# A change to a kernel

A Trainium2 kernel in raw Bass. Each change is traced through the code before it is run; then its result is given, and at the end why.

## The inputs

From the reference program:

~~~python
D_MODEL = 1024
BATCH = 1
SEQ = 1024
DEPTH = 2
DEC_BATCH = 8
DEC_SEQ = 16
PAST_LEN = 256
CHUNK = 64
QBLOCK = 128
N_GROUPS = 4
GROUP_W = D_MODEL // N_GROUPS
MIX_W = N_GROUPS * GROUP_W
EPS = 1e-6
MLA_H = 4
MLA_DN = 64
MLA_DR = 32
MLA_DV = GROUP_W // MLA_H
MLA_R = 128
ROPE_THETA = 10000.0
DIFF_H = 4
DIFF_DH = GROUP_W // (2 * DIFF_H)
SGU_H = 4
SGU_CHUNK = 128
SGU_DC = GROUP_W // SGU_H
GDN_H = 4
GDN_DK = GROUP_W // GDN_H
GDN_DV = GROUP_W // GDN_H
GDN_CONV = 4
GDN_CHUNK = 64
D_FF = 2816
FFN_CONV = 3
T5_BUCKETS = 32
T5_MAX_DIST = 128
IN_COLS = (MLA_H * (MLA_DN + MLA_DR), MLA_R, MLA_DR,
           2 * DIFF_H * DIFF_DH, 2 * DIFF_H * DIFF_DH, 2 * DIFF_H * DIFF_DH,
           GROUP_W, GROUP_W,
           3 * GROUP_W, GROUP_W, GDN_H, GDN_H)
D_IN = sum(IN_COLS)
kernel_name = 'hybrid_streaming_encoder_step'
~~~

The reference program's inputs, by name, type and shape:

~~~text
x_prompt: float32 [1, 1024, 1024]
x_sample: float32 [8, 16, 1024]
cache_mla_latent: float32 [2, 8, 256, 128]
cache_mla_krope: float32 [2, 8, 256, 32]
cache_diff_k: float32 [2, 8, 256, 4, 2, 32]
cache_diff_v: float32 [2, 8, 256, 4, 64]
state_gdn_conv: float32 [2, 8, 3, 768]
state_gdn_s: float32 [2, 8, 4, 64, 64]
state_ffn_conv: float32 [2, 8, 2, 5632]
t5_table: float32 [32, 4]
final_g: float32 [1024]
norm1_g: float32 [2, 1024]
w_in: float32 [2, 1024, 2856]
mla_lat_g: float32 [2, 128]
mla_w_uk: float32 [2, 128, 4, 64]
mla_w_uv: float32 [2, 128, 4, 64]
diff_lam_q1: float32 [2, 32]
diff_lam_k1: float32 [2, 32]
diff_lam_q2: float32 [2, 32]
diff_lam_k2: float32 [2, 32]
diff_sub_g: float32 [2, 64]
sgu_ln_g: float32 [2, 256]
sgu_ln_b: float32 [2, 256]
sgu_w: float32 [2, 4, 128, 128]
sgu_b: float32 [2, 4, 128]
gdn_conv_w: float32 [2, 4, 768]
gdn_a_log: float32 [2, 4]
gdn_dt_bias: float32 [2, 4]
gdn_norm_g: float32 [2, 64]
w_out: float32 [2, 1024, 1024]
norm2_g: float32 [2, 1024]
ffn_w_up: float32 [2, 1024, 5632]
ffn_conv_w: float32 [2, 3, 5632]
ffn_w_down: float32 [2, 2816, 1024]
~~~

## The kernel

This version passes the check below. Parts that the changes do not touch are left out, as marked.

~~~python
from contextlib import ExitStack, contextmanager
import concourse.bass as bass
from concourse import mybir
F32 = mybir.dt.float32
F32R = mybir.dt.float32r
ALU = mybir.AluOpType
ACT = mybir.ActivationFunctionType
AX_X = mybir.AxisListType.X
P = 128
DEPTH = 2
D_MODEL, SEQ, DEC_BATCH, DEC_SEQ, PAST = 1024, 1024, 8, 16, 256
SAMPLE = DEC_BATCH * DEC_SEQ
TOK = SEQ + SAMPLE
KD = D_MODEL // P
TT = TOK // P
PT_TILES = SEQ // P
NB, BLK = 3, TOK // 3
HEADS, HD = 4, 64
MLA_DN, MLA_DR, MLA_R = 64, 32, 128
D_FF = 2816
# ... lines 21 to 26 stand in the diff
MLA_TILES, DIFF_TILES, SGU_TILES, GDN_TILES = 6, 4, 2, 8
MLA_AT, DIFF_AT, SGU_AT, GDN_AT = 0, 6, 10, 12
IN_TILES = 20
PC = {}
_n = 0
for _name, _w in (("norm1_g", KD), ("norm2_g", KD), ("lat_g", 1), ("sub_g", 1), ("gdn_g", 1), ("lam_init", 1),
                  ("one_minus_lam", 1), ("a_log", HEADS), ("dt_bias", HEADS), ("lam_q1", 32), ("lam_k1", 32),
# ... lines 34 to 39 left out
for _name, _w in (("ident", P), ("head_put", 32), ("flip", P), ("flip16", P), ("upto", P),
# ... lines 41 to 47 left out
for _name, _w in (("sel8", DEC_BATCH * 64), ("other8", P), ("first_half", P), ("second_half", P), ("head_get", 4 * P)):
# ... lines 49 to 51 left out
class Link:
    def __init__(self, eng, sem):
        self.eng, self.sem, self.n = eng, sem, 0
    def __call__(self, ins):
        self.n += 1
        ins.then_inc(self.sem, 1)
# ... lines 58 to 64 left out
def ffn_tiles():
    parts = FF_TILES // 2
    tiles, ups = [], 0
# ... lines 68 to 77 left out
def build(nc, d):
    top = ExitStack()
    with top:
        slab = 212736 // 4
        top.enter_context(nc.sbuf_tensor("slab", [P, slab], F32))
        base = nc.sbuf_base - 4 * slab
        used = {}
        def at(name, shape, byte, dtype=F32):
            used[name] = used.get(name, 0) + 1
            size = 4
            for n in shape[1:]:
                size *= n
            byte = int(byte)
            assert byte % 32 == 0 and byte + size <= 4 * slab, (name, byte, size)
            return nc.alloc_sbuf_tensor_at(name if used[name] == 1 else f"{name}_{used[name]}", shape, dtype,
                                           offset=base + byte)
        def R(rows, more=0):
            return 49152 + int(rows * ROW) // 32 * 32 + more
# ... lines 96 to 120 left out
        o_diff = at("o_diff", [P, 2, TOK], R(16))
        gate_b = at("gdn_gate_back", [P, 2, TOK], R(18))
# ... lines 123 to 131 left out
        o_sgu = at("o_sgu", [P, 2, TOK], R(10))
        ss = at("square_sums", [P, NB, BLK], 8576)
        x_keep = nc.dram_tensor("x_keep", (P, KD, TOK), F32, kind="Internal").ap()
        sgu_keep = nc.dram_tensor("sgu_keep", (P, 2, TOK), F32, kind="Internal").ap()
# ... lines 136 to 141 left out
        s_col = at("s_col", [P, PT_TILES, HEADS], R(35, 2176))
        PS = top.enter_context(nc.psum_tensor("PS", [P, 8, 512], F32))
        keep_names = ("w_in0", "w_in1", "w_hi", "w_lo", "x_moved", "kept_out", "out_done", "y_moved")
        lsem = [top.enter_context(nc.semaphore(n)) for n in keep_names]
        w_loaded, (w_hid, w_lod, x_moved, kept_out, out_done, y_moved) = lsem[0:2], lsem[2:]
        def C(name):
            return cst[:, CC[name][0]:CC[name][1]]
        def G(name, a=0, b=None):
            lo, hi = PC[name]
            return par[:, lo + a:(hi if b is None else lo + b)]
        def K8(name, rows, a=0, b=None):
            lo, hi = C8[name]
            rows = rows if isinstance(rows, slice) else slice(0, rows)
            return cst8[rows, lo + a:(hi if b is None else lo + b)]
# ... lines 156 to 165 left out
        def stage(*names):
            with ExitStack() as st:
                sems = [st.enter_context(nc.semaphore(n)) for n in names]
# ... lines 169 to 192 left out
        def w_load(sp, l, n):
# ... lines 194 to 197 left out
            src, w = w_source(l, n)
# ... lines 199 to 245 left out
        def bank(n, b, r=P):
# ... lines 247 to 252 left out
                def _(act):
                    for b in range(NB):
                        if b >= 2:
                            act.wait_ge(sum_ready, b - 1)
                        act.activation(sq[:, b % 2], x[:, :, b * BLK:(b + 1) * BLK], ACT.Square).then_inc(sq_ready, 1)
                    for b in range(NB):
                        act.wait_ge(recip_done, b + 1)
                        act.sqrt(PS[:, b, 0:BLK], PS[:, b, 0:BLK]).then_inc(root_done, 1)
                @block.tensor
                def _(pe):
                    for b in range(NB):
                        pe.wait_ge(sq_ready, b + 1)
                        for k in range(KD):
                            mm = pe.matmul(PS[:, b, 0:BLK], ones[:, :], sq[:, b % 2, k, :],
                                           start=(k == 0), stop=(k == KD - 1))
                        mm.then_inc(sum_ready, 1)
# ... lines 269 to 301 left out
                    def _(sp):
                        sp.dma_start(par[:, :], d["par"][l]).then_inc(pin, 16)
                        for n in range(WSLOTS):
                            w_load(sp, l, n)
                        sp.dma_start(cst[:, :], d["consts"]).then_inc(pin, 16)
                        sp.dma_start(cst8[:, :], d["consts8"]).then_inc(pin, 16)
                        sp.dma_start(x_keep, x[:, :, :]).then_inc(x_moved, 16)
                        for n in range(WSLOTS, 2 * WSLOTS):
                            w_load(sp, l, n)
                        sp.wait_ge(pin, 48)
                        sp.wait_ge(x_moved, 16)
# ... lines 313 to 330 left out
                def _(pe):
                    for b in range(NB):
                        pe.wait_ge(sqr, b + 1)
                        for k in range(KD):
                            mm = pe.matmul(PS[:, b, 0:BLK], ones[:, :], sq[:, b % 2, k, :],
                                           start=(k == 0), stop=(k == KD - 1))
                        mm.then_inc(smr, 1)
# ... lines 338 to 364 left out
                def _(pool):
                    for u in range(0, len(units), 2):
                        rest(pool, u).then_inc(hl, 1)
                    if first:
                        w_low(pool, 0)
                        w_low(pool, 1)
# ... lines 371 to 383 left out
                def _(sp):
                    sp.dma_start(wsT[:, :, :, :], d["sgu_wT"][l]).then_inc(spar, 16)
                    sp.dma_start(ln[:, :, :], d["sgu_ln"][l]).then_inc(spar, 16)
                    sp.dma_start(sb[:, :, :, :], d["sgu_b"][l]).then_inc(spar, 16)
                    for n in range(SV_AT + 4, MLA_W + 4):
                        w_load(sp, l, n)
                    sp.wait_ge(vnr, TT)
                    sp.dma_start(d["o_sv"][l], sv[:, TT - 1, :]).then_inc(so, 16)
                    sp.wait_ge(so, 16)
# ... lines 393 to 409 left out
                def _(pool):
                    for n in range(SU_AT, MLA_W + 2):
                        w_low(pool, n)
# ... lines 413 to 531 left out
                def _(pool):
                    for n in range(MLA_W + 2, OUT_W + 2):
                        w_low(pool, n)
# ... lines 535 to 615 left out
        def diff_stage(l, bias_p, bias_s):
            own = lambda n: "A"
            halves = at("split_rows", [P, 2, 2, TOK], R(24), F32R)
            with stage("prod_ready", "freed_a", "dv_ready", "dv_freed", "lam_link", "lam_exp", "lam_dot", "bias_in",
# ... lines 620 to 643 left out
                def _(pe):
                    products(pe, DQK_W, DIFF_TILES, ready, {"A": fa}, own)
                    token_products(pe, DV_AT, 256, dvr, dvf)
                @block.gpsimd
                def _(pool):
                    for n in range(DQK_W + 2, GDN_W + 1):
                        w_low(pool, n)
                    stack_copies(pool, 0, kq_in, stacked)
                    w_low(pool, GDN_W + 1)
                @block.scalar
                def _(act):
                    w_high(act, DQK_W + 2)
                    act.wait_ge(ldot, 1)
                    act.activation(lam[:, 42:44], lam[:, 40:42], ACT.Exp).then_inc(lexp, 1)
                    for n in range(DIFF_TILES):
                        for b in range(NB):
                            act.wait_ge(ready, n * NB + b + 1)
                            dst = (dkT if n < 2 else dqT)[:, n % 2, b * BLK:(b + 1) * BLK]
                            act.mul(dst, bank(n, b), 1.0 if n < 2 else 32 ** -0.5).then_inc(fa, 1)
                        w_high(act, DQK_W + 3 + n)
                    act.wait_ge(dvr, TT)
                    w_high(act, GDN_W + 1)
                @block.vector
                def _(dve):
# ... lines 668 to 677 left out
                    for n in range(DIFF_TILES):
                        src = (dkT if n < 2 else dqT)[:, n % 2, :]
                        if n >= 2:
                            dve.wait_ge(kept[n % 2], 256)
                        for b in range(NB):
                            cols = slice(b * BLK, (b + 1) * BLK)
                            dve.wait_ge(fa, n * NB + b + 1)
                            dve.tensor_copy(halves[:, n % 2, 0, cols], src[:, cols]).then_inc(high, 1)
                            dve.wait_ge(high, n * NB + b + 1)
                            ins = dve.tensor_tensor(halves[:, n % 2, 1, cols], src[:, cols],
                                                    halves[:, n % 2, 0, cols].bitcast(F32), ALU.subtract)
                        ins.then_inc(split, 1)
# ... lines 690 to 692 left out
        def expand_stage(kT, val, lat_s):
            with stage("wide_ready", "wide_freed", "turned") as (block, (wready, wfreed, tready)):
                @block.tensor
                def _(pe):
                    for pr in range(2):
                        for c in range(2):
                            pe.matmul(PS[:, 2 * pr + c, :], wuk[:, pr * P:(pr + 1) * P],
                                      latT[:, 512 * c:512 * c + 512], start=True, stop=True).then_inc(wready, 1)
                    for t in range(PT_TILES):
                        if t >= 4 and t % 2 == 0:
                            pe.wait_ge(wfreed, t // 2 - 1)
                        pe.matmul(PS[:, 4 + (t // 2) % 2, 256 * (t % 2):256 * (t % 2) + 256],
                                  latT[:, t * P:(t + 1) * P], wuv[:, :], start=True, stop=True).then_inc(wready, 1)
                    pe.transpose(PS[:, 6, 0:P], latT[:, SM], C("ident")).then_inc(tready, 1)
                @block.scalar
                def _(act):
                    for pr in range(2):
                        for c in range(2):
                            act.wait_ge(wready, 2 * pr + c + 1)
                            for e in range(2):
                                act.copy(kT[0:64, 2 * pr + e, 512 * c:512 * c + 512],
                                         PS[64 * e:64 * e + 64, 2 * pr + c, :])
                @block.vector
                def _(dve):
                    for t in range(0, PT_TILES, 2):
                        dve.wait_ge(wready, 4 + t + 2)
                        dve.tensor_copy(val[:, t:t + 2, :], PS[:, 4 + (t // 2) % 2, :].rearrange(
                            "p (a c) -> p a c", a=2)).then_inc(wfreed, 1)
                    dve.wait_ge(tready, 1)
                    dve.tensor_copy(lat_s[:, :], PS[:, 6, 0:P])
                @block.gpsimd
                def _(pool):
                    for hh in range(HEADS):
                        pool.tensor_copy(kT[64:96, hh, :], krT[64:96, 0:SEQ])
                    for half in range(2):
                        cols = slice(64 * half, 64 * half + 64)
                        pool.memset(qT[96:97, :, 0:SEQ].rearrange("p h (i c) -> p h i c", c=P)[:, :, :, cols],
                                    1.0 - half)
                        pool.memset(kT[96:97, :, :].rearrange("p h (i c) -> p h i c", c=P)[:, :, :, cols],
                                    NEG * half)
        ATT_SEMS = ("s_ready", "max_done", "p_done", "r_ready", "p_scaled", "w_ready", "pt_ready", "pt_done", "av_done",
                    "o_done", "att_link")
        def prompt_attention(block, sems, comps, q_of, k_of, v_of, Pb, PTb, stat, bias, o_out, minus_lam=None):
            s_ready, max_done, p_done, r_ready, p_scaled, w_ready, pt_ready, pt_done, av_done, o_done, lnk = sems
            units = [(i, hh) for i in range(PT_TILES) for hh in range(HEADS)]
            U = len(units)
# ... lines 739 to 783 left out
            def _(dve):
                link = Link(dve, lnk)
                def maxima(v):
                    i, hh = units[v]
                    n = P * (i + 1)
                    for c in range(comps):
                        dve.wait_ge(s_ready, comps * v + c + 1)
                        if bias is not None:
                            w = min(n, 256)
                            near = S(v, c)[:, n - w:n]
                            link(dve.tensor_tensor(near, near, bias(hh)[:, 256 - w:256], ALU.add))
                        dve.tensor_reduce(stat[:, 0, v, c:c + 1], S(v, c)[:, 0:n], AX_X, ALU.max,
                                          negate=True).then_inc(max_done, 1)
                maxima(0)
                for v in range(U):
# ... lines 799 to 808 left out
                    if comps == 2:
                        dve.wait_ge(p_scaled, v + 1)
                        dve.scalar_tensor_tensor(out=Pb[:, v % 2, 0, 0:n], in0=Pb[:, v % 2, 1, 0:n],
                                                 scalar=stat[:, 2, v, 1:2], in1=Pb[:, v % 2, 0, 0:n],
                                                 op0=ALU.mult, op1=ALU.add).then_inc(w_ready, 1)
# ... lines 814 to 818 left out
            def _(act):
                def copy_turned(v):
# ... lines 821 to 824 left out
                    act.copy(PTb[:, v % 2, 0:P * (i + 1)], PTP[:, 0:P * (i + 1)]).then_inc(pt_done, 1)
                def copy_out(i):
                    act.wait_ge(av_done, HEADS * (i + 1))
                    act.copy(o_out[:, :, i * P:(i + 1) * P],
                             PS[:, 6 + i % 2, 0:256].rearrange("p (t q) -> p t q", t=2)).then_inc(o_done, 1)
                for v in range(U):
# ... lines 831 to 838 left out
                    if comps == 2:
                        act.wait_ge(r_ready, v + 1)
                        act.mul(Pb[:, v % 2, 0, 0:n], Pb[:, v % 2, 0, 0:n], stat[:, 2, v, 0:1]).then_inc(p_scaled, 1)
                    if v >= 1:
                        copy_turned(v - 1)
                    if hh == 2 and i >= 1:
# ... lines 845 to 948 stand in the diff
            pad = taps - 1
            return pad + SEQ + DEC_BATCH * (pad + DEC_SEQ), pad + SEQ
        def sample_view(row, taps, off, n):
            w, s0 = conv_rows(taps)
            return row[:, s0:w].rearrange("p (b j) -> p b j", b=DEC_BATCH)[:, :, off:off + n]
        def diff_gdn_stage(l, bias):
            pad = GDN_TAPS - 1
            W, S0 = conv_rows(GDN_TAPS)
            L = W - pad
            Pb = at("diff_P", [P, 2, 2, SEQ], R(24))
            PTb = at("diff_PT", [P, SEQ], R(24, 16384))
            stat = at("diff_stat", [P, 3, PT_TILES * HEADS, 2], R(24, 20480))
# ... lines 961 to 965 left out
            att = [(pair, i, e) for pair in range(2) for i in range(PT_TILES) for e in range(2)]
            U = len(att)
            HALF = U // 2
# ... lines 969 to 975 left out
            def turns(i):
                return [slice(t, min(t + 4, i + 1)) for t in range(0, i + 1, 4)]
# ... lines 978 to 991 left out
            with stage(*names) as (block, sems):
# ... lines 993 to 995 left out
                def _(sp):
# ... lines 997 to 1009 left out
                    def projection():
                        for t in range(ITEMS):
# ... lines 1012 to 1015 left out
                            if j == 0 and 0 <= n < 6:
                                sp.wait_ge(cdone, n + 1)
                                sp.dma_start(y_keep[:, n, 0:SEQ], acc[:, 0:SEQ]).then_inc(acc_kept, 16)
# ... lines 1019 to 1021 left out
                            if j == 0 and 6 <= n < GDN_TILES:
                                sp.wait_ge(fa, (n + 1) * NB)
                                sp.dma_start(gate_keep[:, n - 6, :], row[:, n % 2, 0:TOK]).then_inc(row_kept, 16)
# ... lines 1025 to 1082 left out
                def _(pe):
                    def attention():
# ... lines 1085 to 1098 left out
                        def turn(v, j):
                            ts = turns(att[v][1])[j]
# ... lines 1101 to 1151 left out
                def _(dve):
                    def attention():
                        link = Link(dve, dlnk)
                        def maxima(v):
                            pair, i, e = att[v]
                            n = P * (i + 1)
                            w = min(n, 256)
                            for c in range(2):
                                dve.wait_ge(s_ready, 2 * v + c + 1)
                                near = S(c)[:, n - w:n]
                                link(dve.tensor_tensor(near, near, bias[:, 2 * pair + e, 256 - w:256], ALU.add))
                                dve.tensor_reduce(stat[:, 0, v, c:c + 1], S(c)[:, 0:n], AX_X, ALU.max,
                                                  negate=True).then_inc(max_done, 1)
                        maxima(0)
                        yield True
                        for v in range(U):
                            pair, i, e = att[v]
                            n = P * (i + 1)
                            dve.wait_ge(p_done, 2 * (v + 1))
# ... lines 1171 to 1182 stand in the diff
                        dve.tensor_copy(s_col[:, :, :].rearrange("p i (t e) -> p t i e", e=2),
                                        stat[:, 1, :, 0].rearrange("p (t i e) -> p t i e", t=2, e=2))
                        yield True
                    def projection():
                        link = Link(dve, glnk)
                        for t in range(ITEMS):
                            n, j = divmod(t - 26, TILE_ITEMS)
                            if 0 <= n < 6 and j % 2 == 0 and j // 2 < GDN_TAPS:
                                j //= 2
                                r = row[:, n % 2, :]
                                w = G("gdn_conv", n * GDN_TAPS + j, n * GDN_TAPS + j + 1)
# ... lines 1194 to 1199 left out
                                else:
                                    ins = dve.scalar_tensor_tensor(out=acc[:, 0:L], in0=r[:, j:j + L], scalar=w,
                                                                   in1=acc[:, 0:L], op0=ALU.mult, op1=ALU.add)
                                    if j < GDN_TAPS - 1:
                                        link(ins)
                                    else:
                                        ins.then_inc(cdone, 1)
# ... lines 1207 to 1209 left out
                def _(act):
                    def attention():
                        def copy_turned(v, j):
                            ts = turns(att[v][1])[j]
# ... lines 1214 to 1216 left out
                            act.copy(PTb[:, ts.start * P:ts.stop * P],
                                     PS[:, 4, 0:(ts.stop - ts.start) * P]).then_inc(pt_done, 1)
                        def copy_out(m):
                            pair, i = divmod(m, PT_TILES)
                            act.wait_ge(av_done, 2 * (m + 1))
                            act.copy(d_out[:, pair, i * P:(i + 1) * P], PS[:, 5, 0:P]).then_inc(o_done, 1)
# ... lines 1223 to 1241 left out
                    def projection():
                        for t in range(ITEMS):
# ... lines 1244 to 1247 left out
                            if j == 0 and 0 <= u < GDN_TILES * NB:
                                n, b = divmod(u, NB)
                                src = PS[:, 6 + u % 2, 0:BLK]
# ... lines 1251 to 1255 left out
                                if n >= 6:
                                    act.copy(r[:, b * BLK:(b + 1) * BLK], src).then_inc(fa, 1)
                                elif b < 2:
                                    act.copy(r[:, pad + b * BLK:pad + (b + 1) * BLK], src).then_inc(fa, 1)
# ... lines 1260 to 1267 left out
        def gdn_mix_stage(l):
            order = [0, 2, 1, 3]
            LAG = 3
# ... lines 1271 to 1273 left out
            LT = at("decay_gap", [P, HEADS, P], R(22, 2624))
# ... lines 1275 to 1297 left out
            with stage(*names) as (block, sems):
                (s0_in, zeroed, v_zero, g_wide_ready, decay_ready, decay_done, dec_ready, ec_ready, er_done, gap_arg, gap_exp,
                 gap_masked, kv_ready, kb_ready, qd_ready, kbT_ready, kbT_done, gk_ready, nt0_done, qk_done, n0_ready,
                 n0_done, nt_ready, nt_done, n_ready, n_done, inc_ready, sol_done, wT_ready, wT_done, ws_ready,
                 ws_copied, ws_turned, vn_done, st_ready, st_done, o_ready, o_done, ktm_ready, s_out, lnk) = sems
                def levels(t):
                    return 6 if t < PT_TILES else 4
                L = levels(0)
# ... lines 1306 to 1324 left out
                def _(sp):
                    sp.dma_start(x[:, :, :], x_keep).then_inc(x_moved, 16)
                    sp.dma_start(gate_b[:, :, :], gate_keep).then_inc(y_moved, 16)
                    sp.wait_ge(zeroed, 1)
                    for r in range(2):
                        rows = slice(64 * r, 64 * r + 64)
                        sp.dma_start(Sb[rows, :, :, 64 * r:64 * r + 64], d["c_gs"][l, rows]).then_inc(s0_in, 16)
                    sp.wait_ge(st_done, 2 * PT_TILES)
                    for r in range(2):
                        rows = slice(64 * r, 64 * r + 64)
                        sp.dma_start(d["o_gs_p"][l, rows], S[rows, 0, :, 64 * r:64 * r + 64]).then_inc(s_out, 16)
                    sp.wait_ge(st_done, 2 * PT_TILES + 1)
                    for r in range(2):
                        rows = slice(64 * r, 64 * r + 64)
                        sp.dma_start(d["o_gs_s"][l, rows], Sb[rows, :, :, 64 * r:64 * r + 64]).then_inc(s_out, 16)
                    sp.wait_ge(s_out, 64)
                    sp.wait_ge(x_moved, 32)
                    sp.wait_ge(y_moved, 32)
                @block.gpsimd
                def _(pool):
# ... lines 1345 to 1355 left out
                    for b in range(DEC_BATCH):
                        ins = pool.tensor_scalar(ktm[:, b, :], kt[:, PT_TILES % LAG, :], C("batch_of_row")[:, b:b + 1],
# ... lines 1358 to 1360 left out
                def _(pe):
# ... lines 1362 to 1368 left out
                    def prep(t, i):
# ... lines 1370 to 1390 left out
                        elif i == 3:
                            pe.wait_ge(kbT_done, t + 1)
                            for r in range(2):
                                rows = slice(64 * r, 64 * r + 64)
# ... lines 1395 to 1659 left out
                def _(sp):
                    for n in range(OUT_W + 4, FFN_W + 4):
                        w_load(sp, l, n)
# ... lines 1663 to 1714 left out
                def _(pool):
                    for b in range(NB):
                        low(pool, 0, b).then_inc(olp, 1)
                    for n in range(KD):
                        w_low(pool, OUT_W + n + 2)
                        if n >= 2:
                            for b in range(NB):
                                i = NB * (n - 2) + b
                                pool.wait_ge(sqr, i + 1)
                                pool.wait_ge(sqa, i)
                                pool.tensor_tensor(ss[:, b, :], ss[:, b, :], sq[i % 2][:, :], ALU.add).then_inc(sqa, 1)
# ... lines 1726 to 1740 left out
        def ffn_stages(l):
            pad = FFN_TAPS - 1
            W, _ = conv_rows(FFN_TAPS)
            L = W - pad
# ... lines 1745 to 1753 left out
            with stage("aux_in", "up_ready", "up_freed", "down_ready", "added",
# ... lines 1755 to 1760 left out
                def _(sp):
                    sp.dma_start(old[:, :, :], d["c_fconv"][l]).then_inc(aux, 16)
                    for n in range(FFN_W + 4, W_TILES):
                        w_load(sp, l, n)
                    sp.wait_ge(kept, ups)
                    sp.dma_start(d["o_fconv"][l], new[:, :, :]).then_inc(sout, 16)
                    sp.wait_ge(sout, 16)
# ... lines 1768 to 1867 left out
                def _(dve):
# ... lines 1869 to 1902 left out
                    def convolve(c, t):
# ... lines 1904 to 1911 left out
                        for tap in range(1, FFN_TAPS):
                            for a, b in ((0, L // 2), (L // 2, L)):
                                ins = dve.scalar_tensor_tensor(out=acc[:, a:b], in0=row[:, tap + a:tap + b], scalar=w(tap),
# ... lines 1915 to 1937 left out
                    def add(u):
# ... lines 1939 to 1961 left out
        def samples_stage(l, lat_s):
# ... lines 1963 to 1973 left out
            with stage("mla_q_ready", "mla_q_out", "mla_s_ready", "mla_max_done", "mla_p_done", "mla_pn_done",
# ... lines 1975 to 1988 left out
                def _(sp):
                    sp.dma_start(y[:, :, :], y_keep).then_inc(y_moved, 16)
                    sp.wait_ge(y_moved, 16)
# ... lines 1992 to 2080 left out
                def _(act):
                    def latent():
                        yield True
                        yield True
                        for u in range(4):
# ... lines 2086 to 2094 left out
                            act.copy(mPT[:, u % 2, 0:PAST], PS[:, 3, 0:PAST])
                            act.copy(mPT[0:DEC_SEQ, u % 2, PAST:384], PS[0:DEC_SEQ, 3, PAST:384]).then_inc(ptd, 1)
                            yield True
                            yield True
                        yield True
                    def diff():
                        yield True
                        for b in range(DEC_BATCH):
                            act.wait_ge(dmx, b + 1)
                            if b >= 2:
# ... lines 2105 to 2110 stand in the diff
                                act.wait_ge(dav, b - 1)
                            act.copy(WT[:, b % 2, 0:2, :].rearrange("p a c -> p (a c)"), PS[:, 2, 0:128])
                            act.copy(WT[0:DEC_SEQ, b % 2, 2, :], PS[0:DEC_SEQ, 2, 128:192]).then_inc(wd, 1)
                            yield True
# ... lines 2115 to 2120 stand in the diff
                        link = Link(dve, mlnk)
                        def maximum(u):
                            dve.wait_ge(msr, u + 1)
                            dve.tensor_reduce(mstat[:, 0, u:u + 1], PS[:, 5 + u % 2, 0:KEYS], AX_X, ALU.max,
                                              negate=True).then_inc(mmx, 1)
                        dve.tensor_copy(qrs[64:96].rearrange("p b h q -> p h b q"),
                                        qT[64:96, :, SM].rearrange("p h (b q) -> p h b q", b=DEC_BATCH))
# ... lines 2128 to 2147 left out
                        dve.tensor_copy(o_mla[:, :, SM], PS[:, 5, 0:256].rearrange("p (t q) -> p t q", t=2))
                        yield True
                    def diff():
# ... lines 2151 to 2156 left out
                        for t in range(2):
                            for hc in range(4):
                                ins = dve.tensor_scalar(
# ... lines 2160 to 2162 left out
                        ins.then_inc(qd, 1)
# ... lines 2164 to 2179 left out
                        for e in range(2):
                            rows = slice(64 * e, 64 * e + 64)
# ... lines 2182 to 2191 left out
                def _(sp):
                    sp.dma_start(fg[:, :], d["final_g"]).then_inc(fin, 16)
                    sp.wait_ge(fin, 16)
# ... lines 2195 to 2197 left out
                def _(sp):
                    sp.dma_start(d["o_y"], yT[:, :, :]).then_inc(yo, 16)
                    sp.wait_ge(yo, 16)
        with stage("const_in", "hot_ready", "t5_out", "t5_stored", "t5_read", "flip_ready", "setup_link") as (
                block, (const_in, hot_ready, t5_out, t5_stored, t5_read, flip_ready, lnk)):
            if True:
# ... lines 2204 to 2210 left out
                def _(sp):
# ... lines 2212 to 2218 left out
                    for h in range(HEADS):
                        src = bass.AP(d["t5_far"].tensor, h * 512 + 129, [[1, P], [1, 256]])
                        sp.dma_start(fl[:, h * 256:(h + 1) * 256], src).then_inc(t5_read, 16)
                    for h in range(HEADS):
                        for c in range(2):
                            r = 32 * h + 16 * c
                            src = bass.AP(d["t5_far"].tensor, h * 512 + 113, [[1, 16], [1, 256]])
                            sp.dma_start(fl[r:r + 16, 1024:1280], src).then_inc(t5_read, 16)
                            src = bass.AP(d["t5_far"].tensor, h * 512 + 369, [[1, 16], [1, 16]])
                            sp.dma_start(fl[r:r + 16, 1280:1296], src).then_inc(t5_read, 16)
                    sp.wait_ge(lnk, 2)
# ... lines 2230 to 2233 left out
                def _(pe):
                    pe.wait_ge(const_in, 64)
                    pe.matmul(PS[0:HEADS, 0, :], t5[:, :], hot[:, :], start=True, stop=True).then_inc(hot_ready, 1)
                    pe.wait_ge(t5_read, 16 * 20)
                    for c in range(2):
                        pe.matmul(PS[:, 1 + c, :], C("flip"), fl[:, 512 * c:512 * c + 512], start=True, stop=True)
                    pe.matmul(PS[:, 3, 0:272], C("flip16"), fl[:, 1024:1296], start=True, stop=True).then_inc(flip_ready, 1)
                @block.vector
                def _(dve):
# ... lines 2243 to 2250 left out
                    dve.tensor_copy(bias_p[:, :, :], PS[:, 1:3, :].rearrange("p a (h c) -> p (a h) c", c=256)).then_inc(lnk, 1)
# ... lines 2252 to 2254 left out
                    dve.wait_ge(lnk, 1)
                    dve.tensor_scalar(bias_p[0:64, :, 192:256], bias_p[0:64, :, 192:256], NEG, None, ALU.add).then_inc(lnk, 1)
        with nc.Fori(0, DEPTH) as l:
# ... lines 2258 to 2269 left out
            PTb = at("mla_PT", [P, 2, SEQ], R(19.8))
            stat = at("mla_stat", [P, 3, PT_TILES * HEADS, 1], R(21.6))
            with stage(*ATT_SEMS, "caches", "tail_done") as (block, (*sems, caches, tail_done)):
                @block.sync
                def _(sp):
                    sp.dma_start(o_diff[:, :, :], d_out[:, :, :]).then_inc(kept_out, 16)
# ... lines 2276 to 2279 left out
                    for t in range(2):
                        sp.dma_start(cache_dk[:, :, t, PAST:KEYS],
                                     d["o_dk"][l][:, t, SM].rearrange("p (b j) -> p b j", b=DEC_BATCH)).then_inc(caches, 16)
# ... lines 2283 to 2285 left out
                    sp.wait_ge(kept_out, 32)
                    sp.dma_start(own_v[:, :, :], d["o_dv"][l][:, TT - 1, :].rearrange("(b j) c -> j b c", b=DEC_BATCH)
# ... lines 2288 to 2291 left out
                def _(pool):
                    pool.tensor_copy(cache_lT[:, :, PAST:KEYS], latT[:, SM].rearrange("p (b j) -> p b j", b=DEC_BATCH)
                                     ).then_inc(tail_done, 1)
                    pool.wait_ge(tail_done, 1)
                    pool.wait_ge(kept_out, 32)
                    pool.tensor_copy(cache_kr[64:96, :, PAST:KEYS],
                                     krT[64:96, SM].rearrange("p (b j) -> p b j", b=DEC_BATCH))
                prompt_attention(block, sems, 1, lambda hh, i, r: qT[0:r, hh, i * P:(i + 1) * P],
# ... lines 2300 to 2311 stand in the diff
        y_stage()
def layouts(a):
    import numpy as np
    c = np.ascontiguousarray
    o = {}
    o["xT"] = c(np.concatenate([a["x_prompt"].reshape(SEQ, D_MODEL), a["x_sample"].reshape(SAMPLE, D_MODEL)])
                .T.reshape(KD, P, TOK).transpose(1, 0, 2))
    def tiled(w):
        L, K, N = w.shape
# ... lines 2321 to 2327 left out
    cols = [q[..., 0:64].reshape(DEPTH, D_MODEL, 256), q[..., 64:96].reshape(DEPTH, D_MODEL, P),
            swapped(q[..., 64:96]).reshape(DEPTH, D_MODEL, P), w[:, :, 384:512], kr, swapped(kr), zero,
            w[:, :, 544:800], w[:, :, 800:1056], w[:, :, 1312:1568], w[:, :, 1824:2592], w[:, :, 2592:2848]]
# ... lines 2331 to 2366 left out
    put("sub_g", np.tile(a["diff_sub_g"], (1, 2))[:, :, None])
    put("gdn_g", np.tile(a["gdn_norm_g"], (1, 2))[:, :, None])
# ... lines 2369 to 2384 left out
    row, col = i[:, None], i[None, :]
# ... lines 2386 to 2419 left out
    inv = (np.float32(10000.0) ** (-np.arange(0, 32, 2, dtype=np.float32) / np.float32(32))).astype(np.float32)
# ... lines 2421 to 2428 left out
def program(nc, arrays):
# ... lines 2430 to 2434 left out
    d["t5_far"] = nc.dram_tensor("t5_by_distance", (HEADS, 512), F32, kind="Internal").ap()
# ... lines 2436 to 2467 left out
~~~

## The check

Each version is built for the chip and then run in the instruction-level simulator with its race detector on. The run must end, and the outputs must be finite and agree with the reference within bounds. A version can fail by a data race, a semaphore race, a deadlock, NaN or inf, wrong values, a read of memory that it has not written, or a refusal by the build. The simulator fills memory that was never written with NaN and refuses most reads of bytes that still belong to an earlier tile.

## Change 1, to the kernel above

~~~diff
--- before.py
+++ after.py
@@ -21,6 +21,7 @@
 FF_TILES = D_FF // P
 GDN_TAPS, FFN_TAPS = 4, 3
 EPS = 1e-6
+SUB_EPS = 1e-5
 RING = 3
 NEG = -1e30
 SM = slice(SEQ, TOK)
@@ -845,104 +846,107 @@
                         copy_out(i - 1)
                 copy_turned(U - 1)
                 copy_out(PT_TILES - 1)
-        def head_norm_stage(src, tiles, div, eps, scale_of, base=8, gate=None, prepare=None, silu=False, sums_of=None):
-            SLOTS, BACK = 4, 5
+        def head_norm_stage(parts, div, eps, prepare=None, sums_of=None, late=(), load=None):
+            tiles, BACK = len(parts), 4
             rows = 2 * tiles
-            sq = at("head_sq", [P, SLOTS, BLK], R(base))
-            inv = at("head_inv", [8, NB, BLK], R(base + 2))
-            eps_s = at("eps_s", [HEADS, TOK], R(base + 3))
+            SLOTS, PER = 2 * tiles, NB
+            sq = at("head_sq", [P, SLOTS, BLK], R(24))
+            inv = at("head_inv", [8, NB, BLK], R(27))
+            col = at("head_col", [P, TT, 8], R(28))
+            eps_c = at("head_eps", [P, TT, 8], R(28, 288))
             with stage("sq_ready", "sum_ready", "back_ready", "norm_done", "head_link", "recip_done", "root_done",
-                       "silu_done", "eps_ready", "eps_done") as (
-                    block, (sq_ready, sum_ready, back_ready, norm_done, lnk, recip_done, root_done, silu_done,
-                            eps_ready, eps_done)):
-                if gate is not None:
-                    @block.sync
-                    def _(sp):
-                        sp.dma_start(o_sgu[:, :, :], sgu_keep).then_inc(kept_out, 16)
-                        sp.wait_ge(kept_out, 48)
-                def part(ap, n, b):
-                    return ap[:, n, b * BLK:(b + 1) * BLK]
+                       "turned", "row_done", "silu_done", "eps_done") as (
+                    block, (sq_ready, sum_ready, back_ready, norm_done, lnk, recip_done, root_done, turned, row_done,
+                            silu_done, eps_done)):
+                gates = [g for _, _, g in parts if g is not None]
+                def part(ap, b):
+                    return ap[:, b * BLK:(b + 1) * BLK]
                 def walk(sums, back):
                     sums(0)
                     for b in range(NB):
                         if b + 1 < NB:
                             sums(b + 1)
                         back(b)
+                if load is not None:
+                    @block.sync
+                    def _(sp):
+                        load(sp)
                 @block.scalar
                 def _(act):
                     def squares(b):
-                        for n in range(tiles):
+                        for n, (src, _, _) in enumerate(parts):
                             u = b * tiles + n
-                            if u >= SLOTS:
-                                act.wait_ge(sum_ready, u - SLOTS + 1)
-                            act.activation(sq[:, u % SLOTS, :], part(src, n, b), ACT.Square).then_inc(sq_ready, 1)
-                        if gate is not None and b == 1:
-                            for n in range(tiles):
-                                act.activation(gate[:, n, :], gate[:, n, :], ACT.Silu).then_inc(silu_done, 1)
+                            if n == 0 and b >= 2:
+                                act.wait_ge(sum_ready, b - 1)
+                            act.activation(sq[:, u % SLOTS, :], part(src, b), ACT.Square).then_inc(sq_ready, 1)
+                        if b == 1:
+                            for g in gates:
+                                act.activation(g, g, ACT.Silu).then_inc(silu_done, 1)
                     def root(b):
                         act.wait_ge(recip_done, b + 1)
-                        act.sqrt(inv[0:rows, b, :], inv[0:rows, b, :]).then_inc(root_done, 1)
-                    if silu:
-                        for n in range(tiles):
-                            act.activation(src[:, n, :], src[:, n, :], ACT.Silu).then_inc(silu_done, 1)
-                            act.wait_ge(silu_done, n + 1)
-                    if sums_of is not None:
-                        act.wait_ge(eps_ready, 1)
-                        act.activation(eps_s[:, 0:SEQ], PS[0:HEADS, 6:8, :].rearrange("p a b -> p (a b)"), ACT.Square,
-                                       scale=eps ** 0.5).then_inc(eps_done, 1)
+                        cols = col[:, PER * b:PER * (b + 1), 0:rows]
+                        act.sqrt(cols, cols).then_inc(root_done, 1)
+                        act.wait_ge(turned, b + 1)
+                        act.copy(inv[0:rows, b, :], PS[0:rows, 3, 0:BLK]).then_inc(row_done, 1)
                     walk(squares, root)
-                    if silu:
-                        for n in range(tiles, 6):
-                            act.activation(src[:, n, :], src[:, n, :], ACT.Silu)
+                    for src in late:
+                        act.activation(src, src, ACT.Silu)
                 @block.tensor
                 def _(pe):
                     def sums(b):
-                        for n in range(tiles):
-                            u = b * tiles + n
-                            pe.wait_ge(sq_ready, u + 1)
-                            pe.matmul(PS[0:rows, b, 0:BLK], C("head_put")[:, 8 * n:8 * n + rows], sq[:, u % SLOTS, :],
-                                      start=(n == 0), stop=(n == tiles - 1)).then_inc(sum_ready, 1)
+                        pe.wait_ge(sq_ready, (b + 1) * tiles)
+                        for t in range(PER):
+                            for n in range(tiles):
+                                u = b * tiles + n
+                                at_t = t * 8
+                                mm = pe.matmul(PS[:, b, at_t:at_t + rows], sq[:, u % SLOTS, t * P:(t + 1) * P],
+                                               C("head_put")[:, 8 * n:8 * n + rows], start=(n == 0), stop=(n == tiles - 1))
+                        mm.then_inc(sum_ready, 1)
                     def back(b):
                         pe.wait_ge(root_done, b + 1)
+                        if b >= 1:
+                            pe.wait_ge(row_done, b)
+                        for t in range(PER):
+                            mm = pe.transpose(PS[0:rows, 3, t * P:(t + 1) * P], col[:, PER * b + t, 0:rows],
+                                              C("ident"))
+                        mm.then_inc(turned, 1)
+                        pe.wait_ge(row_done, b + 1)
                         for n in range(tiles):
                             u = b * tiles + n
                             if u >= BACK:
                                 pe.wait_ge(norm_done, u - BACK + 1)
-                            pe.matmul(PS[:, NB + u % BACK, 0:BLK], K8("head_get", rows, n * P, (n + 1) * P),
+                            pe.matmul(PS[:, 4 + u % BACK, 0:BLK], K8("head_get", rows, n * P, (n + 1) * P),
                                       inv[0:rows, b, :], start=True, stop=True).then_inc(back_ready, 1)
-                    if sums_of is not None:
-                        for i in range(PT_TILES):
-                            mm = pe.transpose(PS[0:HEADS, 6 + i // 4, i % 4 * P:(i % 4 + 1) * P], sums_of[:, i, :],
-                                              C("ident"))
-                        mm.then_inc(eps_ready, 1)
                     walk(sums, back)
                 @block.vector
                 def _(dve):
                     link = Link(dve, lnk)
+                    link(dve.memset(eps_c[:, :, :], eps))
                     if sums_of is not None:
-                        link(dve.memset(eps_s[:, SM], eps))
+                        link(dve.memset(eps_c[:, PT_TILES, 0:HEADS], SUB_EPS))
+                        e = eps_c[:, 0:PT_TILES, 0:HEADS]
+                        link(dve.tensor_tensor(e, sums_of[:, :, :], sums_of[:, :, :], ALU.mult))
+                        link(dve.tensor_scalar(e, e, SUB_EPS, None, ALU.mult))
                     if prepare is not None:
                         prepare(dve, link)
                     def invert(b):
-                        dve.wait_ge(sum_ready, (b + 1) * tiles)
-                        s = inv[0:rows, b, :]
-                        if sums_of is None:
-                            link(dve.tensor_scalar(s, PS[0:rows, b, 0:BLK], 1.0 / div, eps, ALU.mult, ALU.add))
-                        else:
-                            dve.wait_ge(eps_done, 1)
-                            link(dve.scalar_tensor_tensor(out=s, in0=PS[0:rows, b, 0:BLK], scalar=1.0 / div,
-                                                          in1=eps_s[:, b * BLK:(b + 1) * BLK], op0=ALU.mult, op1=ALU.add))
+                        dve.wait_ge(sum_ready, b + 1)
+                        ts = slice(PER * b, PER * (b + 1))
+                        s = col[:, ts, 0:rows]
+                        sums = PS[:, b, 0:PER * 8].rearrange("p (t h) -> p t h", h=8)[:, :, 0:rows]
+                        link(dve.scalar_tensor_tensor(out=s, in0=sums, scalar=1.0 / div, in1=eps_c[:, ts, 0:rows],
+                                                      op0=ALU.mult, op1=ALU.add))
                         dve.reciprocal(s, s).then_inc(recip_done, 1)
                     def apply(b):
-                        for n in range(tiles):
+                        for n, (src, scale, gate) in enumerate(parts):
                             u = b * tiles + n
                             dve.wait_ge(back_ready, u + 1)
-                            ins = dve.scalar_tensor_tensor(out=part(src, n, b), in0=part(src, n, b), scalar=scale_of(n),
-                                                           in1=PS[:, NB + u % BACK, 0:BLK], op0=ALU.mult, op1=ALU.mult)
+                            ins = dve.scalar_tensor_tensor(out=part(src, b), in0=part(src, b), scalar=scale,
+                                                           in1=PS[:, 4 + u % BACK, 0:BLK], op0=ALU.mult, op1=ALU.mult)
                             if gate is not None:
                                 link(ins)
-                                dve.wait_ge(silu_done, n + 1)
-                                ins = dve.tensor_tensor(part(src, n, b), part(src, n, b), part(gate, n, b), ALU.mult)
+                                dve.wait_ge(silu_done, len(gates))
+                                ins = dve.tensor_tensor(part(src, b), part(src, b), part(gate, b), ALU.mult)
                             ins.then_inc(norm_done, 1)
                     walk(invert, apply)
         def conv_rows(taps):
@@ -1171,12 +1175,12 @@
                             link(dve.reciprocal(stat[:, 2, v, 1:2], stat[:, 1, v, 1:2]))
                             link(dve.tensor_scalar(stat[:, 2, v, 1:2], stat[:, 2, v, 1:2], stat[:, 1, v, 0:1], minus_lam,
                                                    ALU.mult, ALU.mult))
-                            if v + 1 < U:
-                                maxima(v + 1)
-                            yield True
                             dve.scalar_tensor_tensor(out=Pb[:, v % 2, 0, 0:n], in0=Pb[:, v % 2, 1, 0:n],
                                                      scalar=stat[:, 2, v, 1:2], in1=Pb[:, v % 2, 0, 0:n],
                                                      op0=ALU.mult, op1=ALU.add).then_inc(w_ready, 1)
+                            if v + 1 < U:
+                                maxima(v + 1)
+                            yield True
                             yield True
                             for _ in turns(i):
                                 yield True
@@ -2105,6 +2109,9 @@
                                 act.wait_ge(wr, b - 1)
                             act.activation(dP[:, b % 2, :], PS[:, b % 2, 0:KEYS], ACT.Exp, bias=dstat[:, 0, b:b + 1],
                                            accum_out=dstat[:, 1, b:b + 1]).then_inc(dpd, 1)
+                            if b == DEC_BATCH - 1:
+                                act.wait_ge(y_moved, 16)
+                                act.activation(y[:, 0, :], y[:, 0, :], ACT.Silu)
                             yield True
                             act.wait_ge(wr, b + 1)
                             if b >= 2:
@@ -2115,6 +2122,8 @@
                             yield True
                         yield True
                     weave(latent(), diff())
+                    for n in range(1, 4):
+                        act.activation(y[:, n, :], y[:, n, :], ACT.Silu)
                 @block.vector
                 def _(dve):
                     def latent():
@@ -2300,12 +2309,17 @@
                                  lambda hh, at, w, r: kT[0:r, hh, at:at + w],
                                  lambda hh, t: val[:, t, hh * HD:(hh + 1) * HD], Pb, PTb, stat, None, o_mla)
             samples_stage(l, lat_s)
-            head_norm_stage(o_diff, 2, HD, 1e-5, lambda n: G("sub_g"), base=24, sums_of=s_col,
+            head_norm_stage([(y[:, n, :], HD ** -0.5 if n < 2 else 1.0, None) for n in range(4)], 1.0, EPS,
+                            late=(y[:, 4, :], y[:, 5, :]))
+            gdn_mix_stage(l)
+            def gather_sgu(sp):
+                sp.dma_start(o_sgu[:, :, :], sgu_keep).then_inc(kept_out, 16)
+                sp.wait_ge(kept_out, 48)
+            head_norm_stage([(o_diff[:, n, :], G("sub_g"), None) for n in range(2)]
+                            + [(y[:, n, :], G("gdn_g"), gate_b[:, n, :]) for n in range(2)], HD, EPS, sums_of=s_col,
                             prepare=lambda dve, link: link(dve.tensor_tensor(G("sub_g"), G("sub_g"),
-                                                                             G("one_minus_lam"), ALU.mult)))
-            head_norm_stage(y, 4, 1.0, 1e-6, lambda n: HD ** -0.5 if n < 2 else 1.0, base=24, silu=True)
-            gdn_mix_stage(l)
-            head_norm_stage(y[:, 0:2, :], 2, HD, EPS, lambda n: G("gdn_g"), base=24, gate=gate_b)
+                                                                             G("one_minus_lam"), ALU.mult)),
+                            load=gather_sgu)
             out_stage(l)
             ffn_stages(l)
             clear(lsem)
~~~

### Trace

1. Hunks in order.
- H1: adds `SUB_EPS`.
- H2: rewrites `head_norm_stage`: `parts`, `BACK`=4, `SLOTS`=2·tiles; `sq` at R(24), `inv` R(27), `col` R(28), `eps_c` R(28,288); sums become token-major in banks b; transposes into bank 3; back banks 4..7; new semaphores `turned`, `row_done`; `eps_ready` removed.
- H3: in `diff_gdn_stage`, the `Pb` combine moves in front of `maxima(v + 1)`.
- H4, H5: `samples_stage` ACT gains Silu on `y[:, 0..3]`, with one `y_moved` wait.
- H6: three norm calls become two, both with tiles=4; `o_diff` is normalised after `gdn_mix_stage`; the `o_sgu` load moves to `gather_sgu`.

2. Space. `ROW` is left out; TOK·4 = 4608 bytes fits its use as one token row. `sq`: 8·384·4 = 12288 bytes, under 3·4608 = 13824, so it ends before R(27). `inv`: 3·384·4 = 4608, ends at R(28). `col`: 9·8·4 = 288 bytes, so `eps_c` at +288 follows exactly; 288 % 32 = 0 satisfies the assert. The old call with base=24 had `eps_s` in row 27 only. Does row 28 hold something live? `o_diff` spans rows 16–18, `gate_b` 18–20, `o_sgu` 10–12, `s_col` row 35; none touches 24–28. The placement of `y` is left out.

3. ACT squares. `walk` order: squares(0), squares(1), root(0), squares(2), root(1), root(2). Slots u % 8: b=0 uses 0..3, b=1 uses 4..7, b=2 uses 0..3 again. Are slots 0..3 still being read? `act.wait_ge(sum_ready, b - 1)` = 1 at b=2, and `sum_ready` is raised once per b on the last matmul of sums(0). The Trainium skill, "TensorE: Matmul & The Clock Gate", states that matmuls start and end in program order, so that increment covers all twelve.

4. PE sums. `pe.wait_ge(sq_ready, (b + 1) * tiles)` = 4, 8, 12 matches four squares per b. Output `PS[:, b, 8t:8t+8]`, lhsT [128,128], rhs [128,8], both fp32 from partition 0. `head_put` is 32 wide; n=3 reads 24:32. Do three groups in one bank spoil each other? Group t finishes n=0..3 before group t+1 starts. The Trainium skill, "PSUM — Partial Sum Buffer", states that a first matmul clears written-bits and leaves data, so finished groups keep their sums. DVE reads bank b only after `dve.wait_ge(sum_ready, b + 1)`, while PE writes bank b+1.

5. DVE invert. Link-chained memset of `eps_c` to `eps`, then for the second call tile 8, columns 0:4, gets `SUB_EPS`, and tiles 0..7 get s_col²·SUB_EPS. The old code gave Square(√eps·s) = eps·s² with eps 1e-5, and 1e-5 for sample tokens: equal. Columns 0:4 belong to parts 0 and 1 (`o_diff`, two rows per tile); columns 4:8 keep EPS for the GDN parts. `div` = HD for all four. Token tile 3b+t holds tokens 384b+128t, matching the `sq` slice. One input is PSUM, one SBUF. `link(...)` precedes `dve.reciprocal(s, s)`. The body of `Link` after the increment is left out.

6. Root and turn, b=0. `act.wait_ge(recip_done, 1)`, sqrt on `col[:, 0:3]`, `root_done`=1. PE waits for it, transposes [128,8] to `PS[0:8, 3, 128t:128t+128]`, `turned`=1. ACT waits `turned` ≥1, copies to `inv[0:8, 0, :]`, `row_done`=1. PE waits `row_done` ≥ b+1 before reading `inv`. At b=1 the rewrite of bank 3 follows `pe.wait_ge(row_done, b)` = 1. DVE invert(1) writes `col[:, 3:6]`, disjoint from the columns in use.

7. Back banks. 4 + u % 4; u=4 reuses bank 4 behind `norm_done` ≥ 1, u=11 bank 7 behind ≥ 8. `norm_done` rises once per u, after the read of the bank, on the gate multiply when gated. apply(b) overwrites part(src, b); its square was read before `sq_ready` → `sum_ready` → `recip_done` → `back_ready`.

8. Cycle check. PE: sums0, sums1, back0, sums2, back1, back2. DVE: invert0, invert1, apply0, invert2, apply1, apply2. back0 needs root(0), which needs invert0 only. sums2 needs squares(2), which follows root(0). back1 needs apply0, which needs `silu_done` ≥ 2, raised in squares(1). invert2 needs sums2, issued before back1. Every wait is met.

9. Late Silu on `y[:, 4]`, `y[:, 5]` touches tiles outside `parts`, as the old `range(tiles, 6)` did. The `sub_g` product now runs in the second call, on DVE, linked ahead of apply. `kept_out` reaches 48 at the same load as before.

10. H4: is `act.wait_ge(y_moved, 16)` a sound wait? The only earlier printed increment in the layer is `sp.dma_start(y[:, :, :], y_keep).then_inc(y_moved, 16)` in the same stage. The `gate_b` load comes later and `gdn_mix_stage` waits for 32, so 16 names one DMA; `clear(lsem)` resets it per layer. H5's Silus follow the wait on ACT's in-order queue and touch tiles 1..3, disjoint from tile 0. Each tile 0..3 gets Silu once; the old `silu=True` pass is gone. The squares read them in the next stage; the body of `stage` is left out. No printed `samples_stage` line touches `y` elsewhere.

11. H6 lifetime: does `o_diff` survive `gdn_mix_stage`? In the old order it was normalised earlier but consumed in `out_stage`, so it already lived through that stage. `s_col` at R(35,2176) now has to survive it as well. The only printed allocation there is `LT` at R(22,2624); the others are left out. `x` is reloaded there, and its placement is left out too.

12. H3: what ordered the old combine? `link(dve.tensor_scalar(stat[:, 2, v, 1:2], ...))` writes the scalar, and the link orders the combine behind it in both versions. `Pb[:, v % 2]` is written by ACT and covered by `dve.wait_ge(p_done, 2 * (v + 1))`. No `p_scaled` step exists on this path, since both halves use a ratio scalar. Did `maxima(v + 1)` supply a hidden order through `s_ready`? The prior reader of slot v % 2 is PE's turn of v−2, and ACT must already have respected it before writing that slot. `w_ready` now rises earlier, so no wait is harder to meet. `max_done` for v+1 is raised one DVE instruction later, and the combine waits on nothing new. Yields per v remain two plus turns.

13. Weighing. Every new cross-engine access in the printed lines has a closing wait, counts agree on first, middle and last trips, and the epsilons match the old values. The remaining exposure is `s_col` living across `gdn_mix_stage`, which no printed line overwrites. The riskiest new access is the rewrite of bank 3 by the transposes while ACT copies from it, closed by `pe.wait_ge(row_done, b)`. The forecast is that the version passes.

Verdict before the run: it passes the check (chance of passing: 69 in 100).

### Result

The version passed the check. It also gave the right result on a Trainium2 chip.

## Why change 1 passed

A near version failed with a data race:

~~~text
PsumBankConflict: PSUM bank conflict (core 0): DVE READ(PS) and the earlier PE WRITE(PS) both use PSUM bank 0, partitions 0-31, and nothing orders them: the earlier instruction is PE instruction #2865 and engine DVE is only synchronized with PE instructions through #2856.
Prior Instruction I-6644 :  PE Matmult out=[dt.float32@PS_set+40:[[4096, 128], [1, 8]]] in=[dt.float32@cst_55_set+128:[[1390, 128], [1, 8]], dt.float32@head_sq_6586_set+1792:[[3072, 128], [1, 128]]] start_tensor_calc=True stop_tensor_calc=False tile_size=(128, 128) tile_position=(0, 0) 
[cut]
~~~

From that version to this one (the hunks that bear on the fault; 4 others are left out):

~~~diff
--- before.py
+++ after.py
@@ -899,14 +899,14 @@
                             for n in range(tiles):
                                 u = b * tiles + n
-                                at_t = (PER * b + t) * 8
-                                mm = pe.matmul(PS[:, 0, at_t:at_t + rows], sq[:, u % SLOTS, t * P:(t + 1) * P],
+                                at_t = t * 8
+                                mm = pe.matmul(PS[:, b, at_t:at_t + rows], sq[:, u % SLOTS, t * P:(t + 1) * P],
                                                C("head_put")[:, 8 * n:8 * n + rows], start=(n == 0), stop=(n == tiles - 1))
                         mm.then_inc(sum_ready, 1)
                     def back(b):
                         pe.wait_ge(root_done, b + 1)
-                        if b >= 2:
-                            pe.wait_ge(row_done, b - 1)
+                        if b >= 1:
+                            pe.wait_ge(row_done, b)
                         for t in range(PER):
-                            mm = pe.transpose(PS[0:rows, 1 + b % 2, t * P:(t + 1) * P], col[:, PER * b + t, 0:rows],
+                            mm = pe.transpose(PS[0:rows, 3, t * P:(t + 1) * P], col[:, PER * b + t, 0:rows],
                                               C("ident"))
                         mm.then_inc(turned, 1)
@@ -934,5 +934,5 @@
                         ts = slice(PER * b, PER * (b + 1))
                         s = col[:, ts, 0:rows]
-                        sums = PS[:, 0, PER * b * 8:PER * (b + 1) * 8].rearrange("p (t h) -> p t h", h=8)[:, :, 0:rows]
+                        sums = PS[:, b, 0:PER * 8].rearrange("p (t h) -> p t h", h=8)[:, :, 0:rows]
                         link(dve.scalar_tensor_tensor(out=s, in0=sums, scalar=1.0 / div, in1=eps_c[:, ts, 0:rows],
                                                       op0=ALU.mult, op1=ALU.add))
~~~

The most fragile place is `sums(b + 1)` running on PE while DVE's `invert(b)` reads the previous sums: `walk` issues `sums(1)` right after `sums(0)`, and it does not wait for DVE. It holds because `PS[:, b, at_t:at_t + rows]` gives each block its own bank, and `dve.wait_ge(sum_ready, b + 1)` covers every write to that bank.

The near version put all blocks in bank 0 at `(PER * b + t) * 8`. The message's matmul writes offset 40, so 3b + t = 5: b=1, t=2. Its `head_sq` offset 1792 is slot 4 plus 256 columns, so n=0. That is the ninth matmul of `sums(1)`, which fits #2865 against #2856. The DVE read is likely `invert(0)`, reading columns 0:24 after `sum_ready` 1; the message is cut before naming it.

The columns are disjoint, and that does not help. The Trainium skill, "PSUM — Partial Sum Buffer", states that two engines on one bank and quadrant collide even at different addresses; the message agrees. Moving the transposes from banks 1 and 2 (`1 + b % 2`) to bank 3 leaves banks 0 to 2 to the sums. The near version on a chip: not run.

The trace in hindsight. Step 4 decided it: DVE reads bank b after `sum_ready` while PE writes bank b+1. Step 13 ranked bank 3 riskiest; the near version broke at the sum banks.

Step 8, "root(0), which needs invert0 only", is false: root(0) also waits for `turned` ≥ 1 from back0's transposes before raising `row_done`. No cycle follows.

Step 12, "both halves use a ratio scalar", is false: the printed combine multiplies only `Pb[:, v % 2, 1, 0:n]` by the ratio and adds `Pb[:, v % 2, 0, 0:n]` unscaled. The order argued in that step does not depend on it.

Resting on left-out lines or a guess: step 2 (`ROW`, placement of `y`), step 5 (`Link` body), step 10 (`stage` body), step 11 (`s_col` across `gdn_mix_stage`), step 12 (no `p_scaled` on the path, ACT's wait for the `Pb` slot). The pass and the right chip result settle these for the tested inputs.

To carry over. When a pipelined loop lets PE write block b+1's matmul results while DVE or ACT reads block b's, compare the PSUM bank and quadrant of the two accesses, not their columns. They need different banks or quadrants, or a wait that orders them.
